# A change to a kernel

A Trainium2 kernel in Tile for eight cores. Each change is traced through the code before it is run; then its result is given, and at the end why.

## The inputs

From the reference program:

~~~python
D_MODEL = 2048
BATCH = 1
SEQ = 256
DEPTH = 2
N_A_LAYERS = DEPTH // 2
N_B_LAYERS = DEPTH - N_A_LAYERS
N_META = 16
D_FF = 4 * D_MODEL
GDN_HEAD_DIM = 128
GDN_QK_HEADS = D_MODEL // 128
GDN_V_HEADS = 2 * GDN_QK_HEADS
GDN_QK_DIM = GDN_QK_HEADS * GDN_HEAD_DIM
GDN_V_DIM = GDN_V_HEADS * GDN_HEAD_DIM
GDN_CONV_DIM = 2 * GDN_QK_DIM + GDN_V_DIM
GDN_IN_DIM = GDN_CONV_DIM + GDN_V_DIM + 2 * GDN_V_HEADS
GDN_CONV_K = 4
CHUNK = 64
DIFF_HEADS = D_MODEL // 256
DIFF_QK_DIM = 128
DIFF_V_DIM = 2 * DIFF_QK_DIM
DIFF_Q_DIM = DIFF_HEADS * 2 * DIFF_QK_DIM
DIFF_KV_DIM = DIFF_Q_DIM + DIFF_HEADS * DIFF_V_DIM
ROT_DIM = DIFF_QK_DIM // 4
ROPE_THETA = 500000.0
Q_BLOCK = 128
EPS = 1e-6
kernel_name = 'yoco_gdn_diffattn_hybrid'
_drawn_inputs = setup_float32
def setup_float32(seed: int = 0) -> dict:
    key = jax.random.key(0)
    ks = jax.random.split(key, 17)
    f32 = jnp.float32
    def dense(k, shape, fan_in):
        return jax.random.normal(k, shape, f32) * fan_in ** -0.5
    def gain(k, shape):
        return 1.0 + 0.05 * jax.random.normal(k, shape, f32)
    x = jax.random.normal(ks[0], (BATCH, SEQ, D_MODEL), f32)
    meta_tokens = jax.random.normal(ks[1], (N_META, D_MODEL), f32)
    norm_gains = gain(ks[2], (DEPTH, 4, D_MODEL))
    mlp_w_up = dense(ks[3], (DEPTH, D_MODEL, D_FF), D_MODEL)
    mlp_w_down = dense(ks[4], (DEPTH, D_FF, D_MODEL), D_FF)
    gdn_w_in = dense(ks[5], (N_A_LAYERS, D_MODEL, GDN_IN_DIM), D_MODEL)
    gdn_conv_w = dense(ks[6], (N_A_LAYERS, GDN_CONV_K, GDN_CONV_DIM), GDN_CONV_K)
    gdn_a_log = jnp.log(jax.random.uniform(ks[7], (N_A_LAYERS, GDN_V_HEADS), f32, 1.0, 16.0))
    dt = jnp.exp(jax.random.uniform(ks[8], (N_A_LAYERS, GDN_V_HEADS), f32,
                                    math.log(1e-3), math.log(1e-1)))
    gdn_dt_bias = dt + jnp.log(-jnp.expm1(-dt))
    gdn_o_norm = gain(ks[9], (N_A_LAYERS, GDN_HEAD_DIM))
    gdn_w_out = dense(ks[10], (N_A_LAYERS, GDN_V_DIM, D_MODEL), GDN_V_DIM)
    kv_norm = gain(ks[11], (D_MODEL,))
    w_kv = dense(ks[12], (D_MODEL, DIFF_KV_DIM), D_MODEL)
    diff_w_q = dense(ks[13], (N_B_LAYERS, D_MODEL, DIFF_Q_DIM), D_MODEL)
    diff_lambda = 0.1 * jax.random.normal(ks[14], (N_B_LAYERS, 4, DIFF_QK_DIM), f32)
    diff_subln = gain(ks[15], (N_B_LAYERS, DIFF_V_DIM))
    diff_w_o = dense(ks[16], (N_B_LAYERS, DIFF_HEADS * DIFF_V_DIM, D_MODEL), DIFF_HEADS * DIFF_V_DIM)
    return {'x': x, 'meta_tokens': meta_tokens, 'norm_gains': norm_gains,
            'mlp_w_up': mlp_w_up, 'mlp_w_down': mlp_w_down,
            'gdn_w_in': gdn_w_in, 'gdn_conv_w': gdn_conv_w, 'gdn_a_log': gdn_a_log,
            'gdn_dt_bias': gdn_dt_bias, 'gdn_o_norm': gdn_o_norm, 'gdn_w_out': gdn_w_out,
            'kv_norm': kv_norm, 'w_kv': w_kv, 'diff_w_q': diff_w_q, 'diff_lambda': diff_lambda,
            'diff_subln': diff_subln, 'diff_w_o': diff_w_o}
def setup_float32(seed=0):
    import zlib
    import numpy as np
    out = dict(_drawn_inputs(seed))
    spreads = {}
    factors = {'diff_lambda': 14.21}
    for name, (base, spread) in spreads.items():
        noise = np.random.default_rng([zlib.crc32(name.encode()), seed]).standard_normal(out[name].shape)
        drawn = base * np.exp(spread * noise) if base else spread * noise
        out[name] = __import__('jax').numpy.asarray(drawn.astype(out[name].dtype))
    for name, factor in factors.items():
        out[name] = (out[name] * factor).astype(out[name].dtype)
    return out
def setup_inputs():
    return {k: jnp.asarray(v).astype(jnp.bfloat16) for k, v in setup_float32(0).items()}
~~~

## The kernel

This version passes the check below. Parts that the changes do not touch are left out, as marked.

~~~python
import math
import ml_dtypes
import numpy as np
import concourse.bass as bass
from concourse import mybir
BF = mybir.dt.bfloat16
F32 = mybir.dt.float32
ALU = mybir.AluOpType
ACTF = mybir.ActivationFunctionType
AX = mybir.AxisListType
ALL8 = ("core_a", "core_b", "hbm")
GROUPS = [list(range(8))]
D = 2048
KT = 16
# ... lines 15 to 34 left out
def _tables():
# ... lines 36 to 62 left out
    names = [["ident"], ["one", "o128", "U", "nU", "Ustrict", "mneg", "lv1", "lv1T", "lvT2", "lvT4", "lvT8", "lvT16", "lvT32", "lvT64", "nident"]]
    names.append([k for k in t if k not in names[0] + names[1]])
    off, big = {}, []
    for i_, ns in enumerate(names):
        o, cols = 0, []
        for k in ns:
            off[k] = (i_, o, t[k].shape[1])
            cols.append(t[k])
            o += t[k].shape[1]
        big.append(np.concatenate(cols, 1).astype(ml_dtypes.bfloat16))
# ... lines 73 to 80 left out
def kernel(tc, ins, outs):
    nc = tc.nc
    out = outs[0]
    G, T, SY = nc.gpsimd, nc.tensor, nc.sync
    big, off, rope_np = _tables()
    big_d = [nc.inline_tensor(b, name="ctab%d" % i) for i, b in enumerate(big)]
    rope_d = nc.inline_tensor(rope_np, name="rtab")
    pid = nc.sync.partition_id()
# ... lines 89 to 95 stand in the diff
        PM = es.enter_context(tc.psum_pool(name="pmm", bufs=3))
        PG = es.enter_context(tc.psum_pool(name="pg", bufs=5))
        PN = PG
        def st(shape, dt, name):
# ... lines 100 to 109 stand in the diff
            def first(self, i):
                if self.cur is not None:
                    f = self.cur[0]
                    print("PLAN", "%.3f" % (self.t), f[0], f[1], (i.ins if hasattr(i, "ins") else i).name, flush=True)
# ... lines 114 to 119 stand in the diff
                return max(self.wr.get(a.tensor.name, 0.0) for a in aps)
            def op(self, eng, kind, args):
                aps = [a for a in args if hasattr(a, "tensor") and hasattr(a, "space")]
                n = max(int(np.prod(list(a.shape)[1:])) for a in aps)
                slow = any(str(a.space) == "PSUM" or a.dtype == F32 for a in aps if int(np.prod(list(a.shape)[1:])) > 1 or n == 1)
                if eng == "A":
                    c = 0.105 + n / 1400.0
                elif eng == "G":
                    c = 0.15 + n / 540.0
                elif kind in ("tensor_scalar", "tensor_copy"):
                    c = (0.07 + n / 960.0) if slow else 0.12 + n / 3800.0
                elif kind == "reciprocal":
                    c = 0.07 + n * 0.006
# ... lines 133 to 149 stand in the diff
                    for a in aps[2:]:
                        self.wr[a.tensor.name] = max(self.wr.get(a.tensor.name, 0.0), s + c)
                self.end = max(self.end, s + c + 0.08)
            def when(self, lane):
                w = lane[4]
                if w is None:
                    return lane[3]
                if callable(w):
                    r = w()
                    return None if r is None else max(lane[3], r)
                if all(n in self.ev for n in w):
                    return max([lane[3]] + [self.ev[n] for n in w])
                return None
            def run(self):
                while self.lanes:
                    self.lanes.sort(key=lambda l: (l[0], l[1]))
                    times = [self.when(l) for l in self.lanes]
                    known = [x for x in times if x is not None]
                    assert known, "plan stuck: %s" % [(l[0], l[4]) for l in self.lanes]
                    self.t = max(self.t, min(known))
                    i = next(i for i, x in enumerate(times) if x is not None and x <= self.t + 0.05)
                    lane = self.lanes[i]
                    self.cost = 0.0
                    self.lane = lane
                    self.cost = 0.0
                    g_ = lane[2]
                    while g_.gi_yieldfrom is not None and hasattr(g_.gi_yieldfrom, "gi_frame"):
# ... lines 177 to 190 left out
                    if r is None:
                        r = ()
                        lane[3] = max(self.t, end)
                    if r == "end":
                        self.lanes.remove(lane)
                    elif isinstance(r, (int, float)):
                        lane[3] = self.t + r
                    elif isinstance(r, str):
                        lane[4] = (r,)
                    elif isinstance(r, tuple) and r and not isinstance(r[0], str):
                        lane[3] = max(self.t, self.written(r) + 0.08)
                    else:
                        lane[4] = r
        plan = Plan()
        mm_ns = 1 / 1950.0
        def mm(out, lhsT, rhs, start=True, stop=True):
            n = int(np.prod(list(rhs.shape)[1:]))
            plan.cost += max(0.025, n * mm_ns)
            plan.first(T.matmul(out, lhsT, rhs, start=start, stop=stop))
            plan.wr[out.tensor.name] = plan.t + plan.cost + 0.06
        def tr(out, in_, ident):
            plan.cost += max(0.025, int(in_.shape[0]) * mm_ns)
            plan.first(T.transpose(out, in_, ident))
            plan.wr[out.tensor.name] = plan.t + plan.cost + 0.06
        class Eng:
            def __init__(self, eng, kind):
                self.eng, self.kind = eng, kind
            def __getattr__(self, name):
                f = getattr(self.eng, name)
                def call(*a, **k):
                    plan.op(self.kind, name, list(a) + list(k.values()))
                    return f(*a, **k)
                return call
        V, A, Q = Eng(nc.vector, "V"), Eng(nc.scalar, "A"), Eng(nc.gpsimd, "G")
        SHARE = {
            "mg": "c0", "rt1": "c0",
            "km": "c1", "hg": "c1", "rt2": "c1",
# ... lines 228 to 235 stand in the diff
            if tag not in SHARE:
                return S2.tile(shape, dt, name=tag, tag=tag)
            w = 576 if dt == BF else 288
            t = S2.tile([128, w], dt, name=tag, tag=SHARE[tag])
            n = int(np.prod(shape[1:]))
            v = t[0 : shape[0], 0:n]
            return v if len(shape) == 2 else v.rearrange("p (a b) -> p a b", a=shape[1])
        def bank(pool, shape, dt=F32):
# ... lines 244 to 255 left out
        def bc(ap, axis, n):
            shape = list(ap.shape)
            shape.insert(axis, n)
            return ap.unsqueeze(axis).to_broadcast(shape)
        rr = [0]
        def evac(o, i):
            rr[0] += 1
            if rr[0] % 2:
                A.copy(o, i)
# ... lines 265 to 270 left out
        def rsqrt(o, i, e=0, scale=1.0):
            p = o.shape[0]
            shape = list(o.shape)
# ... lines 274 to 281 left out
        CH = [(0, 16), (16, 128), (144, 128)]
        STR = [(0, 144, 18, [0, 1]), (144, 128, 16, [2])]
# ... lines 284 to 286 left out
                self.t = W.tile([128, 1024], BF, name="wu", tag="wu")
# ... lines 288 to 319 left out
        def C(name, p=128, n=None):
            i, o, w = off[name]
            return ct[i][0:p, o : o + (w if n is None else n)]
# ... lines 323 to 326 left out
        G.dma_start(out=rows1[:], in_=ins["norm_gains"].rearrange("l g (k f) -> (l g k) f", f=128))
        G.dma_start(out=rows2[0:1, :], in_=ins["gdn_o_norm"][:, :])
        albc = st([128, 4], BF, "albc")
        dtbc = st([128, 4], BF, "dtbc")
        G.dma_start(out=albc[:], in_=ins["gdn_a_log"][0, :].partition_broadcast(128))
        G.dma_start(out=dtbc[:], in_=ins["gdn_dt_bias"][0, :].partition_broadcast(128))
# ... lines 333 to 410 left out
        for _, _, t in xo:
            next(u for u in ring if u.t is t).rel = 45.0
        sm_ = {}
        def transpose_rows(rows, n, name):
            ps = pview(PG, 128, [n], BF)
            tr(ps, rows[0:n, :], C("ident", n, n))
# ... lines 417 to 419 left out
        def gain(l, g):
            o = (l * 4 + g) * 16
            return sm_["gt"][:, o : o + 16]
        hnS = [
            S2.tile([128, KT, 144], BF, name="hnA", tag="hx0", bufs=1),
            S2.tile([128, KT, 128], BF, name="hnB", tag="hx1", bufs=1),
        ]
        rsx = {}
# ... lines 428 to 443 stand in the diff
            xt = x_t[ci]
            for q in qs:
                ps = pview(PG, 128, [4, n])
                for k in range(4):
                    kk = q * 4 + k
                    mm(ps[:, k, :], xt[kk // 8][0:n, (kk % 8) * 128 : (kk % 8) * 128 + 128], rsx[ci][0:n, 0:n])
                if q != 3 or n < 128:
                    V.tensor_tensor(hn[:, q * 4 : q * 4 + 4, h0 : h0 + n], ps, bc(gain(0, 0)[:, q * 4 : q * 4 + 4], 2, n), ALU.mult)
                else:
                    for k in range(4):
# ... lines 454 to 472 stand in the diff
            plan.sig("hnB")
        def lane_taps():
            yield lambda: 11.0
            cvp = pview(PG, 128, [8, 4], BF)
            for t in range(8):
                tr(cvp[:, t, :], cvr[:, t * 128 : t * 128 + 128], C("ident", 4, 4))
# ... lines 479 to 481 left out
            plan.sig("taps")
        dg = {}
        def make_diag(i, eng):
# ... lines 485 to 503 stand in the diff
            yield lambda: 14.0
            for ci in range(3):
# ... lines 506 to 508 left out
                for k in range(KT):
                    mm(ba[:, ci, :], hnS[ci // 2][:, k, o : o + 128], wba[:, k, :], start=(k == 0), stop=(k == KT - 1))
            aa = st([128, 3, 4], F32, "aa")
# ... lines 512 to 525 stand in the diff
            yield ghl[:],
            gi = pview(PG, 128, [3, 4])
            for ci in range(3):
                for hl in range(2):
                    mm(gi[:, ci, :], C("U"), ghl[:, hl, ci, :], start=(hl == 0), stop=(hl == 1))
            ng = st([128, 3, 4], F32, "ng")
            V.tensor_scalar(ng[:], gi, -1.0, None, ALU.mult)
            for ci in range(3):
                n = CH[ci][1]
                u = pre[ci]
                g_ = lambda hl, h: ghl[0:n, hl, ci, h : h + 1]
                gr = pview(PG, 128, [4, n])
# ... lines 538 to 559 stand in the diff
        slt = P.tile([128, 8, LTOT], BF, name="sl", tag="big1")
        sl = [slt[:, :, 0:144], slt[:, :, 144:272]]
        kqn = [st([128, 2, 2, 144], BF, "kqA"), st([128, 2, 2, 128], BF, "kqB")]
        gz = [st([128, 4, 144], BF, "gzA"), st([128, 4, 128], BF, "gzB")]
        def proj(w, rhs, n, out):
            ps = pview(PM, 128, [2, n])
            for j in range(2):
                for k in range(KT):
                    if k % 4 == 0:
                        yield w.ready(k, j)
                    mm(ps[:, j, :], w.get(k, j), rhs(k), start=(k == 0), stop=(k == KT - 1))
            w.done()
            out.append(ps)
        def post_conv(s, ti, ps):
            s0, n = STR[s][0], STR[s][1]
            A.copy(pc[:, ti : ti + 2, 3 + s0 : 3 + s0 + n], ps)
            yield None
            if ti < 4:
                yield ("taps",)
            cp_ = pview(PG, 128, [2, n])
# ... lines 580 to 586 stand in the diff
            isq = ti == 0
            src = sl[s][:, ti : ti + 2, :]
            sq = sc([128, 2, 144], BF, "l2sq")
            V.tensor_tensor(sq[:, :, 0:n], src, src, ALU.mult)
            yield None
            p2 = pview(PG, 128, [2, n])
# ... lines 593 to 598 stand in the diff
            out = []
            yield from proj(w, lambda k: hnS[s][:, k, :], STR[s][1], out)
            plan.spawn(post_conv(s, ti, out[0]), 2)
            yield 0.0
# ... lines 603 to 610 stand in the diff
                V.tensor_copy(dst, src)
            else:
                A.copy(dst, src)
        def two(p):
            return [pview(PG, p, [2, 128]) for _ in range(2)]
        def lane_inv(s, ci):
            yield ("k%d" % s, "dec%d" % ci)
            c0, n = CH[ci]
            o = c0 - STR[s][0]
# ... lines 620 to 623 left out
            X = sc([128, 4, 128], BF, "xx")[0:n, :, 0:n]
            for h in range(2):
                V.tensor_tensor(X[:, 2 * h : 2 * h + 2, :], bc(kk[:, h], 1, 2), u["db"][0:n, 2 * h : 2 * h + 2, :], ALU.mult)
            yield None
            xtp = pview(PG, n, [4, n], BF)
            for h in range(4):
                tr(xtp[:, h, :], X[:, h, :], C("ident", n, n))
            XT = sc([128, 4, 128], BF, "xxt")[0:n, :, 0:n]
# ... lines 632 to 634 left out
            while b < n:
                levels.append(b)
                b *= 2
            if ci == 0:
                pmt = S2.tile([128, 3, 4, n], BF, name="pm0", tag="pm0", bufs=1)
# ... lines 640 to 687 left out
        def lane_rest(s, ci):
            yield ("k%d" % s, "q%d" % s, "dec%d" % ci)
            c0, n = CH[ci]
# ... lines 691 to 712 left out
                        V.tensor_scalar(kts[0:n, h, :], ktp[:, h // 2, :], u["dl"][0:n, h : h + 1], None, ALU.mult)
# ... lines 714 to 724 left out
        def lane_run():
            for s, ci in ((0, 0), (0, 1), (1, 2)):
                yield ("W%d" % ci, "rest%d" % ci, "v%d_4" % s, "v%d_6" % s)
                c0, n = CH[ci]
# ... lines 729 to 733 left out
                r = sc([128, 4, 128], BF, "gr")
                for i in range(2):
                    for j in range(2):
                        h = 2 * i + j
                        mm(rp[i][:, j, :], sl[s][:, 4 + h, o : o + n], C("nident"), start=True, stop=(S is None))
                        if S is not None:
# ... lines 740 to 744 left out
                for i in range(2):
# ... lines 746 to 748 left out
                    if i:
                        V.tensor_tensor(vn[0:n, 2:4], vp[1], bc(nbeta[0:n, ci, 2:4], 2, 128), ALU.mult)
                    else:
                        for h in (0, 1):
                            A.activation(vn[0:n, h, :], vp[0][:, h, :], ACTF.Copy, scale=nbeta[0:n, ci, h : h + 1])
                u["vn"] = vn
                if ci < 2:
                    yield None
                    sp = two(128)
                    Sn = st([128, 4, 128], BF, "S%d" % ci)
                    for i in range(2):
                        if S is not None:
                            mm(sp[i], C("ident"), Ss[:, 2 * i : 2 * i + 2, :], start=True, stop=False)
                        for j in range(2):
                            h = 2 * i + j
# ... lines 764 to 769 stand in the diff
                    state[0], state[1] = Sn, Ss
                plan.sig("run%d" % ci)
                yield None
        def lane_out():
            for s, ci in ((0, 0), (0, 1), (1, 2)):
                yield ("run%d" % ci, "z%d_0" % s, "z%d_2" % s)
                c0, n = CH[ci]
                o = c0 - STR[s][0]
# ... lines 778 to 780 left out
                for h in range(4):
                    if S is not None:
                        mm(op[:, h, :], S[:, h, :], u["qe"][:, h, :], start=True, stop=False)
                    mm(op[:, h, :], vn[0:n, h, :], u["aq"][0:n, h, :], start=(S is None), stop=True)
                sq = sc([128, 4, 128], BF, "osq")
                A.activation(sq[:, :, 0:n], op, ACTF.Square)
                tg = sc([128, 4, 128], BF, "otg")
                V.scalar_tensor_tensor(tg[:, :, 0:n], op, sm_["onh"], gz[s][:, :, o : o + n], ALU.mult, ALU.mult)
                yield None
                np_ = pview(PG, 128, [4, n])
# ... lines 791 to 796 stand in the diff
                    dst,
                    tg[:, :, 0:n].rearrange("p h (r t) -> p h r t", t=w),
# ... lines 799 to 801 left out
                plan.sig("o%d" % ci)
                yield 0.0
        h_own = [st([128, KT, 18], F32, "hA"), st([128, KT, 16], F32, "hB")]
        def lane_resid():
            yield lambda: 42.0
            for s, q, t in xo:
                nt = STR[s][2]
                ps = pview(PG, 128, [8, nt], BF)
                for k in range(8):
                    tr(ps[:, k, :], t[0:nt, k * 128 : (k + 1) * 128], C("ident", nt, nt))
                V.tensor_copy(h_own[s][:, q * 8 : q * 8 + 8, :], ps)
                yield 0.0
        def bcast_r(r):
            return bc(r, 1, KT)
        def squares(x, half, nt):
            sq = sc([128, 8, 18], BF, "nsq%d" % half)
            A.activation(sq[:, :, 0:nt], x, ACTF.Square)
            return sq
        def reduce_lane(s, nt, recv, hn, gpost, gpre, hsl, final, key):
            mg = sc([128, KT, 18], F32, "mg")[:, :, 0:nt]
            sums = []
            for half in range(2):
                hh = slice(half * 8, half * 8 + 8)
                yield ("%s_r%d" % (key, half),)
                m = pview(PG, 128, [8, nt])
                for r in range(8):
                    mm(m, C("ident"), recv[half][:, r, :], start=(r == 0), stop=(r == 7))
                sums.append(squares(m, half, nt))
                V.tensor_tensor(mg[:, hh], m, bc(gpost[:, hh], 2, nt), ALU.mult)
            yield None
            ps = pview(PG, 128, [nt])
            for half in range(2):
                for k in range(8):
# ... lines 835 to 840 stand in the diff
            if final:
                tp = pview(PG, 128, [2, 128], BF)
                hb = sc([128, KT, 16], BF, "hb")
                V.tensor_tensor(hb[:], h, mg, ALU.add)
                yield None
                hs = [S2.tile([128, 128], BF, name="hsf", tag="hsf%d" % q) for q in range(2)]
                for q in range(2):
                    tr(tp[:, q, :], hb[:, q * 8 : q * 8 + 8, :], C("ident"))
                A.copy(hs[0][:], tp[:, 0])
                V.tensor_copy(hs[1][:], tp[:, 1])
                hx = [S2.tile([128, 1024], BF, name="hxf0", tag="hx%d" % s, bufs=1), P.tile([128, 1024], BF, name="hxf1", tag="big%d" % s)]
# ... lines 852 to 854 left out
                        cc.wait_inc(cc.sems[q], inc, acquire=[hx[q][:]])
                for q in range(2):
# ... lines 857 to 882 stand in the diff
                for i, (hx, hs) in enumerate(zip(hxs, hss)):
                    inc = cc.remote_dma_broadcast_einops(hx[:], hs[:], remote_sem=cc.sems[i], repeat="R p f -> S p R f")
                    cc.wait_inc(cc.sems[i], inc, acquire=[hx[:]])
            hx = hxs if len(hxs) > 1 else hxs[0]
            hn[s] = hx
            plan.sig(key + "_hx", 2.7 if len(hxs) == 1 else 4.2)
        nex = [0]
        def row_parallel(s, nt, w, nk, rhs, hn, gpost, gpre, hsl, final=False, late_=None):
            nex[0] += 1
            key = "x%d" % nex[0]
            n = 8 * nt
            per = 512 // n
            recv = [S2.tile([128, 8, 8 * nt], BF, name="recv", tag="recv%d_%d" % (s, i), bufs=1) for i in range(2)]
            plan.spawn(reduce_lane(s, nt, recv, hn, gpost, gpre, hsl, final, key), 1)
            for half in range(2):
                send = S2.tile([128, 8, 8, 18], BF, name="send", tag="send%d" % half)
                if nt == 18:
                    send = send[:]
                else:
                    send = send[:].rearrange("p r o t -> p (r o t)")[:, 0 : 64 * nt].rearrange("p (r o t) -> p r o t", r=8, o=8)
                o = 0
                while o < 8:
                    m = min(per, 8 - o)
                    ps = pview(PM, 128, [m, n])
                    late = late_ and half == 0 and o == 0
                    for j in range(m):
                        yield w.ready(nk - 1, half * 8 + o + j)
                        for k in range(nk - 2 if late else nk):
                            mm(ps[:, j, :], w.get(k, half * 8 + o + j), rhs(k), start=(k == 0 and not (late and j)), stop=(k == nk - 1))
                    if late:
                        yield late_
                        for j in range(m):
                            for k in (nk - 2, nk - 1):
                                mm(ps[:, j, :], w.get(k, half * 8 + o + j), rhs(k), start=False, stop=(k == nk - 1 and j == m - 1))
                    dst = send[:, :, :, :][:, :, o : o + m, :].rearrange("p r o t -> p o r t")
                    evac(dst, ps.rearrange("p o (r t) -> p o r t", t=nt))
                    o += m
                if half == 1:
                    w.done()
                with tc.collective(replica_groups=GROUPS, shared_outs=[recv[half][:]], sems=1, stream="r%d%d" % (s, half)) as cc:
                    inc = cc.remote_dma_broadcast_einops(recv[half][:], send.rearrange("p r o t -> p r (o t)"), remote_sem=cc.sems[0], rearrange="R p S f -> S p R f")
                    cc.wait_inc(cc.sems[0], inc, acquire=[recv[half][:]])
                plan.sig("%s_r%d" % (key, half), 2.4)
                yield 0.0
            return key
        def hxk(hx, nt, k):
            return hx[:].rearrange("p r (k t) -> p r k t", k=KT)[:, :, k, :]
        def mlp(l, s, nt, key, hn, gpost, gpre, hsl, final=False):
            uw, dw = up_w[l], down_w[l]
            n = 8 * nt
            yield (key + "_hx",)
            act = S2.tile([128, 6, n], BF, name="mact", tag="mact%d" % s, bufs=1)
            act2 = S2.tile([128, 2, n], BF, name="mactb", tag="mactb%d" % s, bufs=1)
            o = 0
            hx = hn[s]
            while o < 8:
                m = min(3, 8 - o)
                ps = pview(PM, 128, [m, n])
                for j in range(m):
                    for k in range(KT):
                        if k % 4 == 0:
                            yield uw.ready(k + 3, 0)
                        mm(ps[:, j, :], uw.get(k, o + j), hxk(hx, nt, k), start=(k == 0), stop=(k == KT - 1))
# ... lines 946 to 956 stand in the diff
        nlam = st([128, 1], F32, "nlam")
        def attn_setup():
            g3 = transpose_rows(rows3, 18, "g3")
            subg = st([128, 2], F32, "subg")
            V.tensor_scalar(subg[:], g3[:, 16:18], 1.0 - LAMBDA_INIT, None, ALU.mult)
            sm_["kvn"], sm_["subg"] = g3[:, 0:16], subg
            lamp = st([128, 2, 128], F32, "lamp")
            lv = lamt[:].rearrange("p (a b c) -> p a b c", a=2, b=2)
# ... lines 965 to 976 stand in the diff
            n = 8 * nt
            A.copy(dst, ps)
            yield None
            pp = pview(PG, 32, [2, n])
            mm(pp, C("perm"), dst)
            c0, s0 = RO[s]
            cs = rope[:, c0 : c0 + 8 * full].rearrange("p (r t) -> p r t", t=full)[:, :, t0:full]
            sn = rope[:, s0 : s0 + 8 * full].rearrange("p (r t) -> p r t", t=full)[:, :, t0:full]
            t2 = sc([32, 2, 144], F32, "rt2")
            t1_ = sc([32, 2, 144], F32, "rt1")
# ... lines 987 to 991 left out
            plan.sig(name)
        def post_v(s, ps, name):
            n = STR[s][1]
            vT = sc([128, 2, 144], BF, "vT")
            A.copy(vT[:, :, 0:n], ps)
            yield None
            for o, m in [(0, 128), (128, 16)] if s == 0 else [(0, 128)]:
                vp = pview(PG, m, [256], BF)
                for j in range(2):
                    tr(vp[:, j * 128 : (j + 1) * 128], vT[:, j, o : o + m], C("ident"))
                vt = st([128, 256], BF, "vt%d_%d" % (s, o))
                V.tensor_copy(vt[0:m, :], vp)
                vts.append((s, o, m, vt))
            plan.sig(name)
# ... lines 1006 to 1014 stand in the diff
                    mm(sp, C("ident"), C("mA"), start=True, stop=False)
                    mm(sp, qT[:, mp, :], kTs[0][:, mp, :], start=False, stop=True)
                else:
                    mm(sp[:, 0:144], qT[:, mp, :], kTs[0][:, mp, :], start=True, stop=True)
                    mm(sp[:, 144:272], C("ident"), C("mB"), start=True, stop=False)
# ... lines 1020 to 1026 stand in the diff
            aw = sc([128, 272], BF, "aw")
            V.scalar_tensor_tensor(aw[:, 0:nk], ex[:, 0, 0:nk], sm[:, 0:1], ex[:, 1, 0:nk], ALU.mult, ALU.add)
            yield None
            yield ("av%d" % s,)
            aTs = []
            for vs_, o, m, vt in list(vts):
                col = o if vs_ == 0 else 144 + o
                tp = pview(PG, m, [128], BF)
                tr(tp, aw[:, col : col + m], C("ident"))
                at = sc([128, 128], BF, "at%d" % len(aTs))
                cp(len(aTs) % 2, at[0:m, :], tp)
                aTs.append((at, m, vt))
            yield None
            op = pview(PG, 128, [2, 128])
            for j in range(2):
                for i, (at, m, vt) in enumerate(aTs):
                    mm(op[:, j, :], vt[0:m, j * 128 : (j + 1) * 128], at[0:m, :], start=(i == 0), stop=(i == len(aTs) - 1))
            sq = sc([128, 2, 128], BF, "asq")
            A.activation(sq[:], op, ACTF.Square)
            yield None
            npp = pview(PG, 128, [128])
            for j in range(2):
# ... lines 1049 to 1054 stand in the diff
            res.append(oa)
            plan.sig("att%d" % s)
        def lane_kq():
            yield ("hnA",)
            yield from conv_lane(0, k_w, 2)
            yield ("hnB",)
            yield from conv_lane(1, k_w, 2)
            yield from conv_lane(0, q_w, 0)
            yield from conv_lane(1, q_w, 0)
            for b in range(2):
                make_diag(2 + b, Q)
            plan.sig("kq")
        hn = [None, None]
        h1 = [h_own[0][:, :, 2:18], h_own[1][:]]
        def stream(s):
            nt = STR[s][2]
            yield ("kq",)
            for b in range(2):
                yield from conv_lane(s, v_w[b], 4 + 2 * b)
            for b in range(2):
                yield from z_lane(s, z_w[b], 2 * b)
            yield tuple("o%d" % ci for ci in STR[s][3])
            plan.stage(11 + 0.5 * s)
            key = yield from row_parallel(s, nt, wo_w, 4, lambda k: oT[s][:, k], hn, gain(0, 1), gain(0, 2), h_own[s][:])
            plan.stage(12 + 0.5 * s)
            key = yield from mlp(0, s, nt, key, hn, gain(0, 3), None, h_own[s][:])
            yield (key + "_hx",)
            hx = hn[s]
            n = 8 * nt
            plan.stage(13 + 0.5 * s)
            hv, hq = [x[:].rearrange("p r (k t) -> p r k t", k=KT) for x in hx]
            t0, full = (2, 18) if s == 0 else (0, 16)
            o_ = []
            yield from proj(kk_w, lambda k: hv[:, :, k, :], n, o_)
            plan.spawn(post_rope(s, nt, o_[0], kTs[s][:], "ak%d" % s), 2)
            qT = S2.tile([128, 2, 128], BF, name="qT", tag="qT")
            yield from proj(qq_w, lambda k: hq[:, :, k, t0:full], 128, o_)
            plan.spawn(post_rope(s, 16, o_[1], qT[:], "aq%d" % s), 2)
            res = []
            plan.spawn(attn(s, hx, qT, res), 2)
            yield from proj(vv_w, lambda k: hv[:, :, k, :], n, o_)
            plan.spawn(post_v(s, o_[2], "av%d" % s), 2)
            yield ("att%d" % s,)
# ... lines 1098 to 1104 stand in the diff
        plan.spawn(lane_inv(0, 1), 3)
        plan.spawn(lane_inv(1, 2), 3)
        plan.spawn(lane_run(), 3)
        plan.spawn(lane_rest(0, 0), 4)
        plan.spawn(lane_rest(0, 1), 4)
        plan.spawn(lane_rest(1, 2), 4)
        plan.spawn(lane_out(), 4)
        plan.spawn(lane_resid(), 5)
        plan.spawn(lane_fold(), 5)
        plan.spawn(lane_kq(), 6)
        plan.spawn(stream(0), 7)
        plan.spawn(stream(1), 8)
        plan.run()
~~~

## The check

Each version is built for the chip and then run in the instruction-level simulator with its race detector on. The run must end, and the outputs must be finite and agree with the reference within bounds. A version can fail by a data race, a semaphore race, a deadlock, NaN or inf, wrong values, a read of memory that it has not written, or a refusal by the build. The simulator fills memory that was never written with NaN and refuses most reads of bytes that still belong to an earlier tile. Tile gives a tile its slot at its first write; tiles of one tag take their slots in the order in which the code first writes them, while other ready work may be reordered; a deadlock over slots is found when the kernel is built.

## Change 1, to the kernel above

~~~diff
--- before.py
+++ after.py
@@ -89,7 +89,7 @@
     import contextlib
     es = contextlib.ExitStack()
     with es:
-        es.enter_context(tc.manual_schedule(engines={mybir.EngineType.PE, mybir.EngineType.SP}))
+        es.enter_context(tc.manual_schedule(engines={mybir.EngineType.PE, mybir.EngineType.SP, mybir.EngineType.DVE, mybir.EngineType.Activation}))
         P = es.enter_context(tc.sbuf_pool(name="per", bufs=1))
         W = es.enter_context(tc.sbuf_pool(name="wring", bufs=RING))
         S2 = es.enter_context(tc.sbuf_pool(name="scr", bufs=2))
@@ -100,10 +100,10 @@
             return P.tile(shape, dt, name=name)
         class Plan:
             def __init__(self):
-                self.lane = None
+                self.lane, self.held = None, {}
                 self.cur = None
                 self.t, self.cost, self.lanes, self.ev, self.pend, self.seq = 0.0, 0.0, [], {}, [], 0
-                self.wr, self.busy, self.end = {}, {"V": [], "A": [], "G": []}, 0.0
+                self.wr, self.busy, self.end = {}, {"V": 0.0, "A": 0.0, "G": 0.0}, 0.0
             def spawn(self, gen, prio, delay=0.0):
                 self.seq += 1
                 self.lanes.append([prio, self.seq, gen, self.t + self.cost + delay, None])
@@ -114,6 +114,13 @@
                     self.cur = None
             def sig(self, name, extra=0.0):
                 self.pend.append((name, max(self.t + self.cost, self.end) + extra))
+            def take(self, name, n):
+                k = self.held.setdefault(name, 0)
+                if self.held[name] >= n:
+                    yield lambda: self.t if self.held[name] < n else None
+                self.held[name] += 1
+            def give(self, name):
+                self.held[name] -= 1
             def stage(self, p):
                 self.lane[0] = p
             def written(self, aps):
@@ -133,17 +140,8 @@
                 else:
                     c = 0.07 + n / (960.0 if slow else 1920.0)
                 s = self.written(aps) + 0.06
-                q = self.busy[eng]
-                at = 0
-                for i, (b, e) in enumerate(q):
-                    if e <= s:
-                        at = i + 1
-                        continue
-                    if b >= s + c:
-                        break
-                    s, at = max(s, e), i + 1
-                q.insert(at, (s, s + c))
-                del q[:-60]
+                s = max(s, self.busy[eng])
+                self.busy[eng] = s + c
                 out = aps[0]
                 self.wr[out.tensor.name] = max(self.wr.get(out.tensor.name, 0.0), s + c)
                 if kind == "activation" and len(args) > 3:
@@ -228,8 +226,8 @@
             "xx": "c2", "rl": "c2",
             "xxt": "c3", "nsq0": "c3",
             "gr": "c4", "nsq1": "c4",
-            "osq": "c7", "sg0": "c7", "vT": "c7", "ar": "c7",
-            "otg": "c8", "sg1": "c8", "asq": "c8",
+            "osq": "c7", "vT": "c7", "ar": "c7",
+            "otg": "c8", "asq": "c8",
             "orr": "c9", "l2sq": "c9", "l2r": "c9", "aw": "c9",
         }
         def sc(shape, dt, tag):
@@ -428,16 +426,20 @@
         def norm_stats(ci):
             n = CH[ci][1]
             xt = x_t[ci]
-            ss = sc([128, 2], F32, "ss")
+            ss = S2.tile([128, 2], F32, name="ss", tag="ss%d" % ci, bufs=1)
             xs = [S2.tile([128, 1024], BF, name="xs", tag=t_, bufs=b_) for t_, b_ in (("send0", 2), ("send1", 2))]
             A.activation(xs[0][0:n, :], xt[0][0:n, :], ACTF.Square, accum_out=ss[0:n, 0:1])
             V.scalar_tensor_tensor(xs[1][0:n, :], xt[1][0:n, :], 1.0, xt[1][0:n, :], ALU.mult, ALU.mult, accum_out=ss[0:n, 1:2])
-            rs = sc([128, 1], F32, "rs")
+            yield None
+            rs = S2.tile([128, 1], F32, name="rs", tag="rs%d" % ci, bufs=1)
             V.tensor_tensor(rs[0:n], ss[0:n, 0:1], ss[0:n, 1:2], ALU.add)
+            yield None
             rsqrt(rs[0:n], rs[0:n], scale=1.0 / D)
+            yield None
             dr = st([128, 128], BF, "dr%d" % ci)
             V.tensor_scalar(dr[0:n, 0:n], C("ident", n, n), rs[0:n], None, ALU.mult)
             rsx[ci] = dr
+            plan.sig("rs%d" % ci)
         def norm_tr(ci, qs=(0, 1, 2, 3)):
             c0, n = CH[ci]
             hn, h0 = (hnS[1], 0) if ci == 2 else (hnS[0], c0)
@@ -454,19 +456,18 @@
                         kk = q * 4 + k
                         A.activation(hn[:, kk, h0 : h0 + n], ps[:, k, :], ACTF.Copy, scale=gain(0, 0)[:, kk : kk + 1])
         cvh = st([128, 8, 4], BF, "cvh")
-        def lane_start():
+        def lane_gains():
             yield lambda: 3.9
             sm_["gt"] = transpose_rows(rows1, 128, "gt")
             sm_["onh"] = transpose_rows(rows2, 1, "g2")[:, 0:1]
-            norm_stats(1)
-            norm_stats(0)
-            yield rsx[1][:],
+            plan.sig("gains")
+        def lane_start():
+            yield ("rs1", "gains")
             norm_tr(1)
-            yield rsx[0][:],
+            yield ("rs0",)
             norm_tr(0)
             plan.sig("hnA")
-            norm_stats(2)
-            yield rsx[2][:],
+            yield ("rs2",)
             norm_tr(2, (0, 1))
             yield 0.0
             norm_tr(2, (2, 3))
@@ -485,19 +486,24 @@
             dg[i] = S2.tile([128, 8, 128], BF, name="dg", tag=("recv0_0", "recv0_1", "mact0", "mact1")[i], bufs=1)
             eng.tensor_tensor(dg[i][:], bc(C("ident"), 1, 8), bc(cvh[:, 2 * i : 2 * i + 2, :].rearrange("p a b -> p (a b)"), 2, 128), ALU.mult)
         def silu(o, i, n):
-            e = sc([128, 2, 144], F32, "sg0")[:, :, 0:n]
+            yield from plan.take("sg", 2)
+            e = S2.tile([128, 2, 144], F32, name="sg", tag="sg")[:, :, 0:n]
             V.tensor_scalar(e, i, -34.0, None, ALU.max)
+            yield None
             A.activation(e, e, ACTF.Exp, scale=-1.0)
             A.activation(e, e, ACTF.Ln, bias=1.0)
-            sg = sc([128, 2, 144], BF, "sg1")[:, :, 0:n]
-            A.activation(sg, e, ACTF.Exp, scale=-1.0)
-            V.tensor_tensor(o, i, sg, ALU.mult)
+            A.activation(e, e, ACTF.Exp, scale=-1.0)
+            yield None
+            V.tensor_tensor(o, i, e, ALU.mult)
+            plan.give("sg")
         nbeta = st([128, 3, 4], F32, "nbeta")
         ghl = st([128, 2, 3, 4], BF, "ghl")
         pre = {0: {}, 1: {}, 2: {}}
         nea = st([128, 4], F32, "nea")
         def lane_decay():
+            yield lambda: 5.0
             A.activation(nea[:], albc[:], ACTF.Exp)
+            yield None
             V.tensor_scalar(nea[:], nea[:], -1.0, None, ALU.mult)
             ba = pview(PG, 128, [3, 8])
             yield ("hnA",)
@@ -512,14 +518,16 @@
             V.tensor_tensor(aa[:], ba[:, :, 4:8], bc(dtbc[:], 1, 3), ALU.add)
             ab = st([128, 3, 4], F32, "ab")
             V.scalar_tensor_tensor(ab[:], aa[:], -1.0, aa[:], ALU.mult, ALU.min)
+            yield None
             A.activation(ab[:], ab[:], ACTF.Exp)
             A.activation(ab[:], ab[:], ACTF.Ln, bias=1.0)
+            th = st([128, 3, 4], F32, "bth")
+            A.activation(th[:], ba[:, :, 0:4], ACTF.Exp, scale=-1.0)
+            yield None
             V.scalar_tensor_tensor(aa[:], aa[:], 0.0, ab[:], ALU.max, ALU.add)
             V.tensor_tensor(aa[:], aa[:], bc(nea[:], 1, 3), ALU.mult)
             V.tensor_copy(ghl[:, 0], aa[:])
             V.tensor_tensor(ghl[:, 1], aa[:], ghl[:, 0], ALU.subtract)
-            th = st([128, 3, 4], F32, "bth")
-            A.activation(th[:], ba[:, :, 0:4], ACTF.Exp, scale=-1.0)
             V.tensor_scalar(th[:], th[:], 1e30, 1.0, ALU.min, ALU.add)
             V.reciprocal(th[:], th[:])
             V.tensor_scalar(nbeta[:], th[:], -1.0, None, ALU.mult)
@@ -538,22 +546,25 @@
                 for h in range(4):
                     for hl in range(2):
                         mm(gr[:, h, :], g_(hl, h).to_broadcast([n, 128]), C("U", n, n), start=(h == 0 and hl == 0), stop=(h == 3 and hl == 1))
+                db = st([128, 4, n], BF, "db%d" % ci)
+                for h in range(4):
+                    (Q if ci else V).tensor_scalar(db[0:n, h, :], C("Ustrict", n, n), nbeta[0:n, ci, h : h + 1], None, ALU.mult)
                 e = S2.tile([128, 512], F32, name="lnt", tag="lnt")[0:n, 0 : 4 * n].rearrange("p (a b) -> p a b", a=4)
                 for h in range(4):
                     V.tensor_scalar(e[:, h, :], gr[0:n, h, :], ng[0:n, ci, h : h + 1], 0.0, ALU.add, ALU.min)
-                db = st([128, 4, n], BF, "db%d" % ci)
-                for h in range(4):
-                    (Q if ci else V).tensor_scalar(db[0:n, h, :], C("Ustrict", n, n), nbeta[0:n, ci, h : h + 1], None, ALU.mult)
                 d = st([128, 4, n], BF, "dm%d" % ci)
-                A.activation(d[0:n], e, ACTF.Exp)
                 eg = st([128, 4, n], BF, "eg%d" % ci)
                 A.activation(eg[:], gr, ACTF.Exp)
-                V.tensor_tensor(db[0:n], db[0:n], d[0:n], ALU.mult)
+                A.activation(d[0:n], e, ACTF.Exp)
                 dl = st([128, 4], F32, "dl%d" % ci)
-                V.tensor_copy(dl[0:n], d[0:n, :, n - 1])
-                V.tensor_tensor(d[0:n], d[0:n], bc(C("U", n, n), 1, 4), ALU.mult)
                 u["d"], u["eg"], u["db"], u["dl"] = d, eg, db, dl
-                plan.sig("dec%d" % ci)
+                def finish(ci=ci, n=n, d=d, db=db, dl=dl):
+                    yield d[:], db[:]
+                    V.tensor_tensor(db[0:n], db[0:n], d[0:n], ALU.mult)
+                    V.tensor_copy(dl[0:n], d[0:n, :, n - 1])
+                    V.tensor_tensor(d[0:n], d[0:n], bc(C("U", n, n), 1, 4), ALU.mult)
+                    plan.sig("dec%d" % ci)
+                plan.spawn(finish(), 2)
                 yield 0.0
         pc = P.tile([128, 8, 3 + LTOT], BF, name="pc", tag="big0")
         V.memset(pc[:, :, 0:3], 0.0)
@@ -580,7 +591,7 @@
             for j in range(2):
                 for tap in range(4):
                     mm(cp_[:, j, :], dg[ti // 2][:, 4 * j + tap, :], pc[:, ti + j, s0 + tap : s0 + tap + n], start=(tap == 0), stop=(tap == 3))
-            silu(sl[s][:, ti : ti + 2, :], cp_, n)
+            yield from silu(sl[s][:, ti : ti + 2, :], cp_, n)
             if ti >= 4:
                 plan.sig("v%d_%d" % (s, ti))
                 return
@@ -593,6 +604,7 @@
             mm(p2, C("o128" if isq else "one"), sq[:, :, 0:n])
             r = sc([128, 2, 144], BF, "l2r")
             rsqrt(r[:, :, 0:n], p2, 1 if isq else 0)
+            yield None
             V.tensor_tensor(kqn[s][:, :, 1 if isq else 0, :], src, r[:, :, 0:n], ALU.mult)
             plan.sig("qk"[1 - isq] + str(s))
         def conv_lane(s, w, ti):
@@ -603,8 +615,10 @@
         def z_lane(s, w, hi):
             out = []
             yield from proj(w, lambda k: hnS[s][:, k, :], STR[s][1], out)
-            silu(gz[s][:, hi : hi + 2, :], out[0], STR[s][1])
-            plan.sig("z%d_%d" % (s, hi))
+            def post_z():
+                yield from silu(gz[s][:, hi : hi + 2, :], out[0], STR[s][1])
+                plan.sig("z%d_%d" % (s, hi))
+            plan.spawn(post_z(), 2)
             yield 0.0
         def cp(eng, dst, src):
             if eng:
@@ -764,6 +778,7 @@
                             mm(sp[i][:, j, :], u["kts"][0:n, h, :], vn[0:n, h, :], start=(S is None), stop=(S is None or j == 1))
                         cp(i, Sn[:, 2 * i : 2 * i + 2], sp[i])
                     if ci == 0:
+                        yield None
                         Ss = st([128, 4, 128], BF, "Ss")
                         for h in range(4):
                             V.tensor_scalar(Ss[:, h, :], Sn[:, h, :], pre[1]["eg"][:, h, 127:128], None, ALU.mult)
@@ -791,6 +806,7 @@
                 mm(np_, C("od128"), sq[:, :, 0:n])
                 rr_ = sc([128, 4, 128], BF, "orr")
                 rsqrt(rr_[:, :, 0:n], np_)
+                yield None
                 w = 2 if ci == 0 else 16
                 dst = oT[s][:] if ci == 2 else oT[s][:, :, :, 2 * ci : 2 + 16 * ci]
                 V.tensor_tensor(
@@ -835,6 +851,7 @@
                     mm(ps, C("od2048"), sums[half][:, k, 0:nt], start=(half == 0 and k == 0), stop=(half == 1 and k == 7))
             r1_ = sc([128, 18], F32, "nr")
             rsqrt(r1_[:, 0:nt], ps)
+            yield None
             r1 = r1_[:, 0:nt]
             V.tensor_tensor(mg, mg, bcast_r(r1), ALU.mult)
             h = hsl
@@ -857,26 +874,30 @@
                     SY.dma_start(out=out[0, s * 128 : s * 128 + 128, q * 1024 : q * 1024 + 1024], in_=hx[q][:])
                 return
             V.tensor_tensor(h, h, mg, ALU.add)
+            yield None
             sums = [squares(h[:, half * 8 : half * 8 + 8], half, nt) for half in range(2)]
-            yield None
+            gains = [gpre] if gpre is not None else [sm_["kvn"], gain(1, 0)]
+            hgs = []
+            for gp in gains:
+                hg = sc([128, KT, 18], F32, "hg")[:, :, 0:nt]
+                V.tensor_tensor(hg, h, bc(gp, 2, nt), ALU.mult)
+                hgs.append(hg)
+            yield tuple(q[:] for q in sums)
             ps = pview(PG, 128, [nt])
             for half in range(2):
                 for k in range(8):
                     mm(ps, C("od2048"), sums[half][:, k, 0:nt], start=(half == 0 and k == 0), stop=(half == 1 and k == 7))
             r2_ = sc([128, 18], F32, "nr")
             rsqrt(r2_[:, 0:nt], ps)
+            yield None
             r2 = r2_[:, 0:nt]
             hxs = [S2.tile([128, 8, KT * nt], BF, name="hx", tag="hx%d" % s, bufs=1)]
-            gains = [gpre]
             if gpre is None:
                 hxs.append(P.tile([128, 8, KT * nt], BF, name="hx2", tag="big%d" % s))
-                gains = [sm_["kvn"], gain(1, 0)]
             hss = []
-            for gp in gains:
+            for hg in hgs:
                 hs = S2.tile([128, KT * nt], BF, name="hs", tag="hs%d" % s)
                 hv = hs[:].rearrange("p (k t) -> p k t", k=KT)
-                hg = sc([128, KT, 18], F32, "hg")[:, :, 0:nt]
-                V.tensor_tensor(hg, h, bc(gp, 2, nt), ALU.mult)
                 V.tensor_tensor(hv, hg, bcast_r(r2), ALU.mult)
                 hss.append(hs)
             with tc.collective(replica_groups=GROUPS, shared_outs=[x[:] for x in hxs], sems=len(hxs), stream="g%d" % s) as cc:
@@ -946,11 +967,15 @@
                 rl = sc([128, 576], BF, "rl")
                 rv_ = rl[:, 0 : m * n].rearrange("p (a b) -> p a b", a=m)
                 A.activation(rv_, ps, ACTF.Relu)
-                V.tensor_tensor(act[:, o : o + m, :] if o < 6 else act2[:], rv_, rv_, ALU.mult)
+                def square(o=o, m=m, rv_=rv_):
+                    yield rv_,
+                    V.tensor_tensor(act[:, o : o + m, :] if o < 6 else act2[:], rv_, rv_, ALU.mult)
+                    plan.sig("%s_act%d" % (key, o))
+                plan.spawn(square(), 2)
                 o += m
             uw.done()
-            yield act[:],
-            return (yield from row_parallel(s, nt, dw, 8, lambda k: act[:, k, :] if k < 6 else act2[:, k - 6, :], hn, gpost, gpre, hsl, final, (act2[:],)))
+            yield (key + "_act0", key + "_act3")
+            return (yield from row_parallel(s, nt, dw, 8, lambda k: act[:, k, :] if k < 6 else act2[:, k - 6, :], hn, gpost, gpre, hsl, final, (key + "_act6",)))
         kTs = [st([128, 2, 144], BF, "kTA"), st([128, 2, 128], BF, "kTB")]
         vts = []
         RO = [(0, 144), (288, 416)]
@@ -965,12 +990,14 @@
             V.tensor_tensor(lamp[:], lv[:, :, 0, :], lv[:, :, 1, :], ALU.mult)
             lams = st([128, 2], F32, "lams")
             V.tensor_reduce(lams[:], lamp[:], AX.X, ALU.add)
+            yield None
             A.activation(lams[:], lams[:], ACTF.Exp)
+            yield None
             V.tensor_tensor(nlam[:], lams[:, 1:2], lams[:, 0:1], ALU.subtract)
             V.tensor_scalar(nlam[:], nlam[:], -LAMBDA_INIT, None, ALU.add)
         def lane_fold():
             yield lambda: 50.0
-            attn_setup()
+            yield from attn_setup()
         def post_rope(s, nt, ps, dst, name):
             t0 = 18 - nt if s == 0 else 0
             full = 18 if s == 0 else 16
@@ -1006,9 +1033,10 @@
         def attn(s, hx, qT, res):
             yield ("aq%d" % s, "ak%d" % s)
             nk = 144 if s == 0 else 272
-            ex = sc([128, 2, 272], F32, "ex")
+            ex = S2.tile([128, 2, 272], F32, name="ex", tag="ex", bufs=1)
             mx = sc([128, 2], F32, "mx")
             sm = sc([128, 2], F32, "sm")
+            sps = []
             for mp in range(2):
                 sp = pview(PG, 128, [nk])
                 if s == 0:
@@ -1020,7 +1048,10 @@
                     mm(sp[:, 144:272], qT[:, mp, :], kTs[1][:, mp, :], start=False, stop=True)
                 V.tensor_reduce(mx[:, mp : mp + 1], sp, AX.X, ALU.max)
                 V.tensor_scalar(mx[:, mp : mp + 1], mx[:, mp : mp + 1], -(128.0 ** -0.5), None, ALU.mult)
-                A.activation(ex[:, mp, 0:nk], sp, ACTF.Exp, bias=mx[:, mp : mp + 1], scale=128.0 ** -0.5, accum_out=sm[:, mp : mp + 1])
+                sps.append(sp)
+            for mp in range(2):
+                A.activation(ex[:, mp, 0:nk], sps[mp], ACTF.Exp, bias=mx[:, mp : mp + 1], scale=128.0 ** -0.5, accum_out=sm[:, mp : mp + 1])
+            yield None
             V.reciprocal(sm[:], sm[:])
             V.tensor_tensor(sm[:, 1:2], sm[:, 1:2], nlam[:], ALU.mult)
             V.tensor_scalar(ex[:, 1, 0:nk], ex[:, 1, 0:nk], sm[:, 1:2], None, ALU.mult)
@@ -1049,6 +1080,7 @@
                 mm(npp, C("od256"), sq[:, j, :], start=(j == 0), stop=(j == 1))
             ar = sc([128, 128], F32, "ar")
             rsqrt(ar[:], npp)
+            yield None
             oa = S2.tile([128, 2, 128], BF, name="oa", tag="oa")
             for j in range(2):
                 V.scalar_tensor_tensor(oa[:, j, :], op[:, j, :], sm_["subg"][:, j : j + 1], ar[:], ALU.mult, ALU.mult)
@@ -1098,7 +1130,10 @@
             key = yield from row_parallel(s, 16, wo2, 2, lambda k: res[0][:, k, :], hn, gain(1, 1), gain(1, 2), h1[s])
             plan.stage(14 + 0.5 * s)
             yield from mlp(1, s, 16, key, hn, gain(1, 3), None, h1[s], final=True)
-        plan.spawn(lane_start(), 0)
+        for ci in (1, 0, 2):
+            plan.spawn(norm_stats(ci), 0.1 * ci)
+        plan.spawn(lane_gains(), 0.25)
+        plan.spawn(lane_start(), 0.3)
         plan.spawn(lane_taps(), 2)
         plan.spawn(lane_decay(), 2)
         plan.spawn(lane_inv(0, 0), 3)
~~~

### Trace

1. The diff, in order:
 - manual_schedule gains DVE and Activation.
 - Plan: `held`, `take`, `give`; `busy` becomes one float per engine.
 - SHARE drops sg0/sg1.
 - norm_stats becomes a generator; tags ss0..2 and rs0..2, bufs=1.
 - lane_start splits off lane_gains.
 - silu becomes a generator on own tag "sg".
 - lane_decay: yields, `th` moved, `finish` lanes that signal dec.
 - post_conv, z_lane, lane_run, lane_out: yields; `post_z` spawned.
 - reduce_lane: `hg` (slot c1) written before the second rsqrt.
 - mlp: `square` lanes and string events.
 - attn_setup becomes a generator; attn: "ex" bufs=1, both score banks live together.
 - Spawns at the end.

2. What does listing DVE and Activation change? Their instructions now follow the order in which the plan issues them. Semaphores and slot waits still come from Tile, so data order holds. The new danger is a cycle: an op on V waits for a slot whose last reader stands later on V. Each tag holding a tile across a yield needs a test.

3. Do the plan mechanics hold? `take` yields a lambda only when held >= n. The lambda returns None until a `give`, and the resumed lane increments before another lane is tested. `yield None` becomes `()`, stored in `lane[4]`; `all` over nothing is true and the lane resumes at `lane[3] = max(self.t, end)`. `yield rv_,` and `yield d[:], db[:]` are tuples whose first item is not a string, so they take the `written` branch. `self.busy[eng] = s + c` fits the floats. These close.

4. norm_stats: for ci=1, `ss` columns 0 and 1 are written by A and V, `rs` by V, then rsqrt, then `dr`; `rsx[ci] = dr` precedes `plan.sig("rs%d")`. lane_start waits on ("rs1","gains"), then rs0, then rs2. `sm_["gt"]` is set before sig("gains"), so `gain(0, 0)` is defined when norm_tr runs. xs: three tiles on each two-slot send tag; the third waits only for an earlier tile with no reader beyond its writer. No cycle.

5. silu: can a third `e` block V? `take("sg", 2)` admits two, and `give` follows the V multiply that last reads `e`. The third first write therefore stands behind a release already issued. `e` is F32, used in place; V's last op has one PSUM input and one SBUF input, which the Trainium skill's PSUM page permits. The clamp at -34 still keeps Exp finite. Closed.

6. z_lane: the PM bank now lives until `post_z` ends. Its multiply depends on `out[0]` and `e` only. PM has 3 banks: z_0 pending, z_2 in progress and another stream's proj make three. Post_conv frees its bank by one A.copy at once. A fourth would stall PE only until work already issued or a priority 2 lane frees it. Not a certain cycle.

7. lane_decay: `th` is now written by A from `ba` before the V chain, and V reads `th` after the yield; `min 1e30` stands before the add and reciprocal. `finish` binds ci, n, d, db, dl by defaults; dec is signalled after the masked `d`. lane_inv and lane_rest wait for dec. `lnt`: V writes, A reads in the same segment. `db` for ci>0 is written by Pool in SBUF, legal. Closed.

8. c9 (l2sq, l2r, orr, aw; two slots): `l2r` now lives over a yield until V reads it. Three post_conv lanes inside the l2 part would be needed to block V. Each proj of stream 0 streams 2*16*144 columns, about 2.4 us at 1950 per us, and each of stream 1 2*16*128, about 2.1 us, and silu admits two at a time, so the lanes arrive spaced. Two live tiles fit. orr comes after k and q. Possible only under a pile-up.

9. "nr": r1_ and r2_ of one lane follow each other, and there are two streams, so at most two are live. "nsq0"/"nsq1": the first pair is read by PE before the second is written. Closed.

10. c1 (km, hg, rt2; two slots): a reduce with `gpre` None writes two `hg` tiles and reads them after the PE sum, rsqrt and a yield, about 1.5 us. Can a third c1 tile be first written on V in between? km is over, since o0..o2 precede row_parallel. The streams are staged 11, 11.5, 12, 12.5, 13, so stream 1's first `hg` likely precedes stream 0's second reduce. For stream 1's second reduce, stream 0 stands at stage 13 and its post_rope writes `rt2`. Down-projection end to r1 is 2.4 us plus the sums, while kk and qq projections take about 2.4 and 2.1 us. An `rt2` write could fall inside the window; V would then wait for a reader behind itself. Whether it does depends on weight arrival (`w.ready`) and lines left out, so it stays possible, not shown.

11. mlp: `rl` (c2, two slots) is written by A at o=0, 3, 6 and read by `square` on V. `square` has priority 2, and 48 matmuls stand between relus, so square 1 is issued before relu 3. `act` columns 0-5 are signalled by act0 and act3, and act2 by act6 through `late_`. The signal names match: o takes 0, 3, 6. Tile still orders the reads themselves. Tags mact0/mact1 first held dg[2], dg[3], read by the v convs, which both streams issue before they wait for o.

12. attn: two `sp` banks of at most 272*4 = 1088 bytes each, within a 2 KiB bank; PG has 5, plus `op`. V's `mx` instructions for both are issued before A's Exp, and the bias column is its own. `ex` with one slot: stream 1's write comes a whole stage later than stream 0's `aw`. attn_setup runs through `yield from`, and nlam is read after 50 us work.

13. Space: "sg" adds 2*1152 = 2304 bytes, "ex" returns 2176, ss/rs add a few small tiles; the growth is a few hundred bytes. The total cannot be formed.

14. Weighing: no value, bounds or ordering fault follows from the printed lines; the rewritten lanes keep every producer before its reader. The remaining fault is a slot cycle on the in-order V queue, riskiest at `hg` in c1, with c9 and the PM banks behind it; it depends on plan times. The riskiest access that closes is the reuse of `e` in silu, by `yield from plan.take("sg", 2)`. The forecast is a pass, with a deadlock as the main alternative.

Verdict before the run: it passes the check (chance of passing: 58 in 100).

### Result

The version deadlocked.

~~~text
concourse.bass_interp.DeadlockException: Deadlock detected!
Tile hx_3481 (needed by I-3484, InstRemoteDMABroadcastHostgenTriggerAnt from kernel.py::903) is waiting for a slot of tag 'hx0' of pool 'scr' (bufs=1); all of that tag's slots are held by hx_2736.
Tile wu_369 (needed by I-370, InstDMACopy from kernel.py::349) is waiting for a slot of tag 'wu' (without tag= or offset=, a tile's tag is its name) of pool 'wring' (bufs=37); all of that tag's slots are held by wu_295, wu_297, wu_299, wu_301, wu_303, wu_305, wu_307, wu_309, wu_311, wu_313, wu_315, wu_317, wu_319, wu_321, wu_323, wu_325, wu_327, wu_329, wu_331, wu_333, wu_335, wu_337, wu_339, wu_341, wu_343, wu_345, wu_347, wu_349, wu_351, wu_353, wu_355, wu_357, wu_359, wu_361, wu_363, wu_365, wu_367.
Tile rt2_3084 (needed by I-3088, InstTensorTensor from kernel.py::220) is waiting for a slot of tag 'c1' of pool 'scr' (bufs=2); all of that tag's slots are held by hg_3078, hg_3080.
If the tiles on a line above must be live at the same time, raise bufs= for their tag or give some of them another tag.
Core 0, ins I-372, InstDMACopy from kernel.py::349 deadlocked waiting for instruction I-370, InstDMACopy from kernel.py::349 to start in instruction I-372
Core 0, ins I-374, InstDMACopy from kernel.py::349 deadlocked waiting for instruction I-372, InstDMACopy from kernel.py::349 to start in instruction I-374
Core 0, ins I-382, InstDMACopy from kernel.py::349 deadlocked waiting for instruction I-380, InstDMACopy from concourse/kernel
~~~

## Trying a fix

Step 10 found it: `rt2_3084` waits for `c1`, whose two slots `hg_3078` and `hg_3080` await readers later on V; the first message lines likely follow from this. `rt2` needs a slot outside `c1`; `c9`, then holding only `aw`, costs no space and leaves plan order unchanged.

~~~diff
--- before.py
+++ after.py
@@ -223,5 +223,5 @@
         SHARE = {
             "mg": "c0", "rt1": "c0",
-            "km": "c1", "hg": "c1", "rt2": "c1",
+            "km": "c1", "hg": "c1", "rt2": "c9",
             "xx": "c2", "rl": "c2",
             "xxt": "c3", "nsq0": "c3",
~~~

`c1` then serves `km` and `hg` alone, so `rt2` cannot stand on V before the readers of the `hg` pair. In `c9`, each stream's `rt2` tiles precede its `aw`, so both `aw` tiles cannot block one. Both tags use 1152-byte slots, so the total is unchanged. The residual risk is a later slot cycle hidden by this stop, such as stream 0's third `hg` meeting stream 1's pair; the projections and attention between make that unlikely. Chance of passing: 74 in 100.

The patched version passed the check.

The pass confirms that moving `rt2` out of `c1` ends the slot cycle; the patched version was not run on a chip. "cannot stand on V before the readers" is false: `rt2` may still be issued there, but it no longer needs a slot those readers free. The patch cures the fault and gives up only separate slots for `rt2` and the tiles of `c9`. The `hg` of stream 0 that could meet stream 1's pair is its fourth, not its third: its first reduce writes one and its second two. No gate keeps that one out of `c1`, so the pass covers the order that the plan made. The lines that write and read `rt2`, 987 to 991, are left out.

## Why change 1 failed

The deciding rule comes from the change itself. With DVE listed in `manual_schedule`, V keeps issue order, so a first write on V must not need a slot whose release stands behind it on V.

Before the change DVE was not listed, so ready work on V could be reordered, and each `hg` was read by the very next statement, with no yield in which another lane could be issued.

On a chip. The build stops while the instructions are being ordered, so no program exists and nothing reaches a chip.

The trace in hindsight. Step 10 found the place and left it open: "An `rt2` write could fall inside the window … so it stays possible, not shown." It set projection times of about 2.4 and 2.1 us beside the 2.4 us plus the sums that follow the down-projection, never counted the window of "about 1.5 us", and left the outcome to weight arrival and lines left out. No printed gate keeps the two apart.

The code showed it structurally: with `gpre` None one lane fills both `c1` slots across `yield tuple(q[:] for q in sums)` and `yield None`, while `post_rope` lanes are spawned at priority 2 and may run in those gaps. Silu received `plan.take("sg", 2)`; `hg` received no such guard. Step 2 had already stated the test to apply. Step 14 then ranked this cycle first and still forecast a pass.

The PM and `c9` suspicions of steps 6 and 8 do not appear among the printed slot lines, and the patched version passed with `rt2` added to `c9`. The reason in Step 10's "km is over, since o0..o2 precede row_parallel" is false for stream 0, which by `STR[s][3]` waits only for o0 and o1; no `km` tile is made in this kernel, the message does not name `km`, and the patched version leaves the tag in `c1`.

Step 11's 48 matmuls between relus holds only for the first gap: the last group has m=2, so 32 stand before the third relu, which does not touch this fault. The pair `rt1` and `mg` in `c0` has the same gate as `rt2` and `hg` but a lower count: a stream's `rt1` waits for its `_hx` event, which is signalled after the last reader of its own `mg` is issued, so at most the other stream's `mg` is then held, in one of two slots, where the other stream's two `hg` fill both slots of `c1`.

To carry over. When a change fixes an engine's issue order and stretches a tile's life across yields, count the tag's slots against every other lane that can first-write that tag in the gap. If no gate in the code keeps such a lane out, estimated lane times do not close the cycle.
